# A change to a kernel

A Trainium2 kernel in Tile. Each change is traced through the code before it is run; then its result is given, and at the end why.

## The inputs

From the reference program:

~~~python
D_MODEL = 1024
BATCH = 1
SEQ = 256
DEPTH = 1
CHUNK = 64
N_META = 16
BLOCK = math.gcd(N_META, CHUNK)
N_MIXERS = 2
N_LAYERS_A = (DEPTH + N_MIXERS - 1) // N_MIXERS
N_LAYERS_B = DEPTH // N_MIXERS
EPS = 1e-6
D_FF = 2816
A_HEADS = 8
A_DK = D_MODEL // 2 // A_HEADS
A_DV = D_MODEL // A_HEADS
A_CONV = 4
A_QK = A_HEADS * A_DK
A_V = A_HEADS * A_DV
A_COLS = 2 * A_QK + 2 * A_V + 2 * A_HEADS
B_HEADS = 8
B_DK = 128
B_DV = D_MODEL // B_HEADS
B_F = B_HEADS * B_DK
B_I = B_HEADS * B_DV
B_COLS = 2 * B_F + 2 * B_I
DEPTH_2 = 2
N_A_LAYERS = DEPTH_2 // 2
N_B_LAYERS = DEPTH_2 - N_A_LAYERS
NEG_INF = -1e30
GDN_QK_HEADS = 8
GDN_V_HEADS = 16
GDN_HEAD_DIM = 128
GDN_QK_DIM = GDN_QK_HEADS * GDN_HEAD_DIM
GDN_V_DIM = GDN_V_HEADS * GDN_HEAD_DIM
GDN_CONV_DIM = 2 * GDN_QK_DIM + GDN_V_DIM
GDN_IN_DIM = GDN_CONV_DIM + GDN_V_DIM + 2 * GDN_V_HEADS
GDN_CONV_WIDTH = 4
GDN_CHUNK = 64
SWA_Q_HEADS = 16
SWA_KV_HEADS = 4
SWA_GROUP = SWA_Q_HEADS // SWA_KV_HEADS
SWA_WINDOW = 128
def setup_inputs(seed=0):
    out = dict(first_inputs(seed))
    for name, value in second_inputs(seed + 1).items():
        if name != "x":
            out[name + "_2"] = value
    return out
def setup_inputs(seed=0):
    import zlib
    import numpy as np
    out = dict(_drawn_inputs(seed))
    spreads = {}
    factors = {'a_conv_b': 3.451,
     'a_norm_w_2': 4.205,
     'a_out_norm_w_2': 6.774,
     'kv_norm_w_2': 8.0,
     'b_norm_w_2': 8.0,
     'b_sinks_2': 197.091,
     'ffn_norm_w_2': 4.184,
     'ffn_conv_b_2': 4.063,
     'final_norm_w_2': 22.533,
     'rel_bias_table_2': 3.201}
    for name, (base, spread) in spreads.items():
        noise = np.random.default_rng([zlib.crc32(name.encode()), seed]).standard_normal(out[name].shape)
        drawn = base * np.exp(spread * noise) if base else spread * noise
        out[name] = jnp.asarray(drawn.astype(out[name].dtype))
    for name, factor in factors.items():
        out[name] = (out[name] * factor).astype(out[name].dtype)
    return out
~~~

## The kernel

This version passes the check below. Parts that the changes do not touch are left out, as marked.

~~~python
import math
from contextlib import ExitStack, contextmanager
import numpy as np
import concourse.bass as bass
import concourse.tile as tile
from concourse import mybir
from concourse._compat import with_exitstack
F32 = mybir.dt.float32
F32R = mybir.dt.float32r
I32 = mybir.dt.int32
AF = mybir.ActivationFunctionType
ALU = mybir.AluOpType
AX = mybir.AxisListType
PSUM = bass.MemoryType.PSUM
DRAM = bass.MemoryType.DRAM
D = 1024
KD = 8
NM = 16
SEQ = 256
TT = NM + SEQ
KF = 22
EPS = 1e-6
NEG = -1e30
G_COL = 0
AC_W = 96
AC_B = AC_W + 32
GC_W = AC_B + 8
FC_W = GC_W + 128
FC_B = FC_W + 2 * 132
# ... lines 30 to 36 stand in the diff
K_TRI = 128
K_ML = 256
NKC = 512
class Weave:
    def __init__(self, pe, dve):
        self.pe, self.fill_dve = pe, dve
        self.now = self.dve = self.block = self.pool = 0.0
        self.done, self.fillers, self.chains, self.active, self.delayed = set(), [], [], [], []
        self.free = [0.0] * 8
    def mark(self, *name):
        self.done.add(name)
    def work(self, d, after=0.0):
        self.dve = max(self.dve, self.now + after) + d
        return self.dve
    def later(self, gen, t):
        self.delayed.append([t, gen])
    def gate(self, depth):
        while self.now < self.free[-depth]:
            yield self.free[-depth]
    def step(self):
        while self.fillers:
            try:
                r = next(self.fillers[0])
            except StopIteration:
                self.fillers.pop(0)
                return True
            self.block = 1e9
            if r is None:
                self.now += self.pe
                self.work(self.fill_dve)
                return True
            if isinstance(r, float):
                self.block = r
            return False
        self.block = 1e9
        return False
    def advance(self, c, pool):
        try:
            cost, lat, d = next(c[1])
            self.now += cost
            c[0] = (self.work(d) if d else self.now) + lat
        except StopIteration:
            pool.remove(c)
    def need(self, name):
        while name not in self.done:
            ready = [c for c in self.delayed if c[0] <= self.now]
            if ready:
                self.advance(ready[0], self.delayed)
            elif not self.step():
                self.now = min([c[0] for c in self.delayed] + [self.block])
    def run(self, conc):
        while self.chains or self.active or self.delayed or self.fillers:
            for c in list(self.chains):
                if len(self.active) < conc and all(d in self.done for d in c[0]):
                    self.active.append([self.now, c[1]])
                    self.chains.remove(c)
            pick = None
            for pool in (self.delayed, self.active):
                for c in pool:
                    if pick is None and c[0] <= self.now:
# ... lines 97 to 99 left out
            elif not self.step():
                self.now = min([c[0] for c in self.delayed + self.active] + [self.block])
@with_exitstack
def stack_kernel(ctx, tc, w, xt, cols, rows, gw, baw, rel, kc, kb, out):
    nc = tc.nc
    V, S, P_, T_ = nc.vector, nc.scalar, nc.gpsimd, nc.tensor
    const = ctx.enter_context(tc.tile_pool(name="const", bufs=1))
    wraw = ctx.enter_context(tc.tile_pool(name="wraw", bufs=4))
    wspl = ctx.enter_context(tc.tile_pool(name="wspl", bufs=5))
# ... lines 109 to 120 left out
    def after(first, then):
        tc.add_manual_dep(then.ins, first.ins.name,
                          mybir.DependencyInfo(mybir.DependencyClass.NoSync, mybir.DependencyReason.DATA),
                          reason="order")
    lastw, lastmm = [None], [None]
# ... lines 126 to 130 left out
    def load_half(u, raw=None):
        if raw is None:
            raw = whole.get(u)
            if raw is None:
                raw = wraw.tile([128, 1024], F32, name="raw", tag="raw")
            lastw[0] = nc.sync.dma_start(out=raw, in_=w[u // 2, :, (u % 2) * 1024:(u % 2) * 1024 + 1024])
# ... lines 137 to 140 left out
        hi = pool.tile([128, 1024], F32R, name="whi", tag="whi")
        lo = pool.tile([128, 1024], F32R, name="wlo", tag="wlo")
        for c in ((0, 512), (512, 1024)):
            S.copy(hi[:, c[0]:c[1]], raw[:, c[0]:c[1]])
# ... lines 145 to 149 left out
    def more_weights(first, tiles):
        with tc.tile_pool(name="wx", bufs=3) as pool:
            state["extra"], state["end"] = pool, (first + tiles) // 8
            yield
# ... lines 154 to 163 left out
    def wtile(base, i):
        t = base + i
        hf = t // 8
        u = hf
# ... lines 168 to 171 left out
        ahead(hf, u)
        hi, lo, _ = state["half"][hf]
# ... lines 174 to 182 left out
    raw0 = wraw.tile([128, 1024], F32, name="raw", tag="raw")
# ... lines 184 to 188 left out
    for u in range(1, 4):
        raws.append(wraw.tile([128, 1024], F32, name="raw", tag="raw"))
# ... lines 191 to 202 left out
    S.activation(out=dm0, in_=epsc[:, 0:1], func=AF.Silu)
# ... lines 204 to 245 left out
        V.tensor_scalar(out=t.bitcast(I32), in0=v.bitcast(I32), scalar1=1, scalar2=None,
                        op0=ALU.logical_shift_right)
        V.tensor_scalar(out=y.bitcast(I32), in0=t.bitcast(I32), scalar1=-1, scalar2=0x5f3759df,
                        op0=ALU.mult, op1=ALU.add)
# ... lines 250 to 255 left out
    def warm(ps, n, dep=None):
        for _ in range(n):
            ins = T_.matmul(ps[:, 0:128], ones, ones, start=True, stop=True)
            if dep is not None:
                after(dep, ins)
    class Norm:
# ... lines 262 to 266 left out
        def add(self, src, warm=True):
            a = self.acc[:, :self.T]
            if self.pe is not None:
                sq = wk.tile([128, TT], F32, name="sq", tag="sq", bufs=3)
                S.activation(out=sq[:, :self.T], in_=src, func=AF.Square)
# ... lines 272 to 275 left out
            elif self.n == 0:
                S.activation(out=a, in_=src, func=AF.Square)
            else:
                sq = wk.tile([128, TT], F32, name="sq", tag="sq", bufs=3)
                S.activation(out=sq[:, :self.T], in_=src, func=AF.Square)
# ... lines 281 to 288 left out
        def finish(self, half=False, act=True, fill=(0, 0)):
# ... lines 290 to 296 left out
            if pa is None:
                pa = ps_ax()
                for src in (self.acc, self.last):
                    for i, o in enumerate(offs):
                        ins = T_.matmul(pa[:, i:i + 1], src[:, o:o + 128], ones[:, 0:1],
                                        start=src is self.acc and i == 0, stop=src is self.last and i == n - 1)
                if fill[0]:
                    warm(pw, fill[0], ins)
# ... lines 305 to 314 left out
            for i, o in enumerate(offs):
                wd = NM if (T == TT and i == 0) else 128
                ins = T_.transpose(pb[:, o:o + wd], rt[:wd, i:i + 1].to_broadcast([wd, 128]), ident[:wd, :wd])
            if fill[1]:
                warm(pw, fill[1], ins)
            rb = wk.tile([128, TT], F32, name="rb", tag="rb", bufs=2)
            S.copy(rb[:, :T], pb[:, :T])
# ... lines 322 to 325 left out
        S.activation(out=xh[:, k, t0:], in_=hk, func=AF.Identity, scale=gcol(gi, k))
        V.scalar_tensor_tensor(out=xl[:, k, t0:], in0=hk, scalar=gcol(gi, k),
                               in1=xh[:, k, t0:].bitcast(F32), op0=ALU.mult, op1=ALU.subtract)
    def prep_full(k, gi, t0, rb):
# ... lines 330 to 332 left out
        V.scalar_tensor_tensor(out=xn[:, :T], in0=hk, scalar=gcol(gi, k), in1=rb[:, :T],
                               op0=ALU.mult, op1=ALU.mult)
        S.copy(xh[:, k, t0:], xn[:, :T])
        V.tensor_tensor(out=xl[:, k, t0:], in0=xn[:, :T], in1=xh[:, k, t0:].bitcast(F32), op=ALU.subtract)
# ... lines 337 to 341 left out
    def split(dh, dl, src):
        S.copy(dh, src)
        V.tensor_tensor(out=dl, in0=src, in1=dh.bitcast(F32), op=ALU.subtract)
    def down(base, kt, rhs, T, t0, post, fin, group=0, pss=None):
# ... lines 346 to 353 left out
        with tc.tile_pool(name="yg", bufs=1) as yp:
# ... lines 355 to 365 left out
    def ffn(base, T, t0, rb, conv, post, fin, group=4, gi=None):
        with tc.tile_pool(name="hid", bufs=1) as hp, more_weights(base, 66 * KD):
# ... lines 368 to 411 left out
    nc.gpsimd.dma_start(out=rowt, in_=bass.AP(tensor=rows.tensor, offset=rows.offset, ap=[[0, 128], [1, 64]]))
# ... lines 413 to 425 left out
    def lnsig(x, n, pool, dep=None):
        a = pool.tile([128, n], F32, name="lg_a")
        V.scalar_tensor_tensor(out=a, in0=x, scalar=-1.0, in1=x, op0=ALU.mult, op1=ALU.max)
        e = pool.tile([128, n], F32, name="lg_e")
        ins = S.activation(out=e, in_=a, func=AF.Exp, scale=-1.0)
        if dep is not None:
            after(dep, ins)
        V.tensor_scalar(out=a, in0=e, scalar1=2.0, scalar2=None, op0=ALU.add)
        V.reciprocal(a, a)
        y = pool.tile([128, n], F32, name="lg_y")
        V.tensor_tensor(out=y, in0=e, in1=a, op=ALU.mult)
        V.tensor_tensor(out=a, in0=y, in1=y, op=ALU.mult)
        V.tensor_scalar(out=e, in0=a, scalar1=1.0 / 17.0, scalar2=None, op0=ALU.mult)
        for d in (15, 13, 11, 9, 7, 5, 3):
            V.scalar_tensor_tensor(out=e, in0=e, scalar=1.0 / d, in1=a, op0=ALU.add, op1=ALU.mult)
        V.scalar_tensor_tensor(out=e, in0=e, scalar=1.0, in1=y, op0=ALU.add, op1=ALU.mult)
# ... lines 442 to 448 left out
    with tc.tile_pool(name="ml", bufs=1) as mp, tc.tile_pool(name="mw", bufs=2) as mq, more_weights(base, 32 * KD):
# ... lines 450 to 453 left out
        P_.memset(va[:, 0, :, 0:128], 0.0)
        P_.memset(va[:, :, :, 128:130], 1.0)
        wmt = [mp.tile([128, 256], F32, name=f"wm{i}") for i in range(4)]
        for t in wmt:
            P_.memset(t, 0.0)
# ... lines 459 to 474 left out
        def ev_v(m, ps):
# ... lines 476 to 481 left out
            S.copy(va[:, 1:3, m, 0:128], pt[:, 0:256].rearrange("p (a b) -> p a b", a=2))
            S.copy(va[:16, 0, m, 0:128], pt[:16, 256:384])
# ... lines 484 to 496 left out
        V.tensor_tensor(out=gr, in0=psg[:16, :TT], in1=rb[:16, :], op=ALU.mult)
# ... lines 498 to 502 left out
        V.tensor_tensor(out=g_sb, in0=pgt[:, 0:48].rearrange("p (a b) -> p a b", a=3),
                        in1=rowt[:, 0:16].unsqueeze(1).to_broadcast([128, 3, 16]), op=ALU.add)
# ... lines 505 to 509 left out
        V.tensor_scalar(out=fx, in0=fx, scalar1=0.0, scalar2=None, op0=ALU.min)
        V.scalar_tensor_tensor(out=lff, in0=lg, scalar=-2.0, in1=fx, op0=ALU.mult, op1=ALU.add)
# ... lines 512 to 523 left out
        V.scalar_tensor_tensor(out=G_[:16, 0, :], in0=psf[:16, 0:8], scalar=-1.0, in1=g_sb[:16, 0, 0:8],
                               op0=ALU.mult, op1=ALU.add)
        V.scalar_tensor_tensor(out=G_[:, 1:3, :], in0=psf[:, 8:24].rearrange("p (a b) -> p a b", a=2), scalar=-1.0,
                               in1=g_sb[:, 1:3, 0:8], op0=ALU.mult, op1=ALU.add)
# ... lines 528 to 536 left out
        V.tensor_tensor_scan(out=mt, data0=gt, data1=gt, initial=0.0, op0=ALU.max, op1=ALU.max)
# ... lines 538 to 545 left out
        def exp_after(ins):
            after(lastsilu[0], ins)
        def sc(hp):
# ... lines 549 to 551 left out
            for hd, pa in zip(hds, pas):
                for i in range(2):
                    T_.transpose(pa[:, i * 128:i * 128 + 128], M_[:, i, hd:hd + 1].to_broadcast([128, 128]), ident)
# ... lines 555 to 569 left out
                exp_after(S.activation(out=wm[:16], in_=pa[:16, 0:256], func=AF.Exp, scale=-1.0, bias=G_[:16, 0, hd:hd + 1]))
                V.scalar_tensor_tensor(out=wm[:16], in0=pa[:16, 256:512], scalar=0.125, in1=wm[:16], op0=ALU.mult,
                                       op1=ALU.mult)
                V.scalar_tensor_tensor(out=wx, in0=pq[:, 0:384], scalar=0.125, in1=wx, op0=ALU.mult, op1=ALU.mult)
                wms[hd], wxs[hd] = wm, wx
        def num(hd):
            wm, wx = wms.pop(hd), wxs.pop(hd)
            pn = ps_mm()
            T_.matmul(pn[:, 0:130], wm[:, 0:128], va[:, 0, hd, :], start=True, stop=False)
            T_.matmul(pn[:, 0:130], wx[:, 0:128], va[:, 1, hd, :], start=False, stop=True)
            T_.matmul(pn[:, 256:386], wm[:, 128:256], va[:, 0, hd, :], start=True, stop=False)
            T_.matmul(pn[:, 256:386], wx[:, 128:256], va[:, 1, hd, :], start=False, stop=False)
            T_.matmul(pn[:, 256:386], wx[:, 256:384], va[:, 2, hd, :], start=False, stop=True)
            pnv = pn.rearrange("p (a b) -> p a b", a=2)
            dn = sm.tile([128, 2], F32, name="dn", tag="dn")
            V.tensor_copy(dn, pnv[:, :, 128])
            V.scalar_tensor_tensor(out=dn, in0=dn, scalar=-1.0, in1=dn, op0=ALU.mult, op1=ALU.max)
            V.scalar_tensor_tensor(out=dn, in0=dn, scalar=2.0, in1=em[:, :, hd], op0=ALU.mult, op1=ALU.max)
            V.reciprocal(dn, dn)
            hb = mq.tile([128, 2, 128], F32, name="hb", tag="hb")
            for i in range(2):
                S.activation(out=hb[:, i, :], in_=pnv[:, i, 0:128], func=AF.Copy, scale=dn[:, i:i + 1])
            pns[hd] = hb
        def fin_head(hd):
            hb = pns.pop(hd)
            pt = ps_ax()
            for i in range(2):
                T_.transpose(pt[:, i * 128:i * 128 + 128], hb[:, i, :], ident)
            y = mq.tile([128, 256], F32, name="my", tag="my")
            V.scalar_tensor_tensor(out=y, in0=ogs.pop(hd), scalar=1.0, in1=pt[:, 0:256], op0=ALU.add, op1=ALU.mult)
            split(hh[:, hd, :], hl[:, hd, :], y)
        def ogp(m):
            ps = proj_m(base, ogpos[m], KD, xrhs(NM), SEQ)
            t = wk.tile([128, TT], F32, name="ot", tag="fu0", bufs=3)
            V.tensor_tensor(out=t[:, :SEQ], in0=ps, in1=rb[:, NM:], op=ALU.mult)
            og = mq.tile([128, SEQ], F32, name="og", tag="og", bufs=6)
            S.activation(out=og, in_=t[:, :SEQ], func=AF.Tanh, scale=0.5)
            ogs[m] = og
        for i in range(4):
            kqp(4 + i)
            ogp(i)
        em = mp.tile([128, 2, 8], F32, name="em")
        V.tensor_tensor(out=em, in0=F_, in1=M_, op=ALU.add)
        exp_after(S.activation(out=em, in_=em, func=AF.Exp, scale=-1.0))
        V.tensor_scalar(out=em, in0=em, scalar1=2.0, scalar2=None, op0=ALU.mult)
        sc(0)
        for i in range(8):
            num(i)
            if i % 2 == 0:
                ogp(4 + i // 2)
                if i < 6:
                    sc(i // 2 + 1)
            if i:
                fin_head(i - 1)
        fin_head(7)
        base += 24 * KD
        down(base, 8, lambda k: (hh[:, k, :], hl[:, k, :]), SEQ, NM, (3, False), fin, group=4)
        base += 8 * KD
    _, rb = n2.finish()
# ... lines 629 to 635 stand in the diff
    gx_ = gvp.tile([128, 4096], F32, name="gx", tag="Vn")
    xg = gx_[:, 0:2048].rearrange("p (k t) -> p k t", k=KD)
    u0 = base // 8 + 66
    whole.update({u0: gx_[:, 2048:3072], u0 + 1: gx_[:, 3072:4096], u0 + 2: None, u0 + 3: None})
    def fin(m):
        S.activation(out=xg[:, m, :], in_=h[:, m, NM:], func=AF.Identity, scale=gcol(6, m))
        if m == 0:
            n3.append(Norm(SEQ, True))
        n3[0].add(h[:, m, NM:])
    ffn(base, SEQ, NM, rb, None, (5, True), fin)
    base += 66 * KD
    _, rb = n3[0].finish()
    n4 = Norm(SEQ)
    with tc.tile_pool(name="gd", bufs=1) as gp, tc.tile_pool(name="gw", bufs=2) as gq:
        def unit():
            return gp.tile([128, SEQ], F32, name="u1k", tag="u1k", bufs=55)
        def unit_r():
            return gp.tile([128, SEQ], F32R, name="u1k", tag="u1k", bufs=55)
        Vn = gvp.tile([128, 2, 16, 128], F32, name="Vn", tag="Vn")
        bat = unit()
        nc.gpsimd.dma_start(out=bat, in_=baw.rearrange("p a b -> p (a b)"))
        pss = ps_mm("mm")
        qT, kT = {}, {}
        def conv4(c, ps, scaled=True):
            if not scaled:
                zr = wk.tile([128, TT], F32, name="zr", tag="sq", bufs=3)[:, :SEQ]
                V.tensor_tensor(out=zr, in0=ps, in1=rb[:, :SEQ], op=ALU.mult)
                ps = zr
            wc = lambda tap: colt[:, GC_W + tap * 32 + c:GC_W + tap * 32 + c + 1]
            y = wk.tile([128, TT], F32, name="gy", tag="fu0", bufs=3)[:, :SEQ]
            S.activation(out=y, in_=ps, func=AF.Copy, scale=wc(3))
            for d in (1, 2, 3):
                V.scalar_tensor_tensor(out=y[:, d:], in0=ps[:, :SEQ - d], scalar=wc(3 - d), in1=y[:, d:],
                                       op0=ALU.mult, op1=ALU.add)
            return y
        pos = {km: i for i, km in enumerate(GD_ORDER)}
        fill = Weave(pe=0.32, dve=0.14)
        nfill = [0]
        def ps_fill(late):
            if not late:
                return ps_mm()
            nfill[0] += 1
            return ps_mm("st") if nfill[0] % 3 else ps_ax()
        tanh0 = [None]
        def tanh_silu(dst, y):
            t = wk.tile([128, TT], F32, name="vs", tag="fu1", bufs=2)[:, :SEQ]
            tanh0[0] = S.activation(out=t, in_=y, func=AF.Tanh, scale=0.5)
            V.scalar_tensor_tensor(out=dst, in0=t, scalar=1.0, in1=y, op0=ALU.add, op1=ALU.mult)
        def ev_qk(m, ps):
            y = conv4((m + 8) % 16, ps, m >= 4)
            dst = unit()
            (kT if m < 8 else qT)[m % 8] = dst
            tanh_silu(dst, y)
            t = fill.work(1.2 if m >= 4 else 1.55)
            fill.free.append(t)
            fill.later(sumsq(m, dst), fill.work(0.34, t + 0.6 - fill.now) + 0.3)
        def sumsq(m, src):
            sq = wk.tile([128, TT], F32, name="sq", tag="sq", bufs=3)
            S.activation(out=sq[:, :SEQ], in_=src, func=AF.Square)
            yield 0.0, 1.0, 0.0
# ... lines 696 to 698 left out
            fill.mark("q", m)
            yield 0.43, 0.0, 0.0
        def qkp(m):
            late = ("g",) in fill.done
            yield from fill.gate(3)
            ps = ps_fill(late)[:, :SEQ]
            b0 = base + pos["kq"[m // 8], m % 8] * KD
            for k in range(KD):
                mm3(ps, wtile(b0, k), xrhs(NM)(k), k == 0, k == KD - 1)
                yield
            ev_qk(m, ps)
        def vp(m):
            late = ("g",) in fill.done
            yield from fill.gate(3)
            ps = ps_fill(late)[:, :SEQ]
            b0 = base + pos["v", m] * KD
            for k in range(KD):
                mm3(ps, wtile(b0, k), xrhs(NM)(k), k == 0, k == KD - 1)
                yield
# ... lines 718 to 720 left out
            fill.free.append(t)
            fill.later(vt(m, y), fill.work(0.34, t + 0.6 - fill.now) + 0.3)
        def vt(m, y):
            while ("n",) not in fill.done:
                yield 0.0, 0.5, 0.0
# ... lines 726 to 731 left out
            fill.mark("v", m)
            yield 0.43, 0.0, 0.0
        bar = gp.tile([32, SEQ], F32, name="bar")
        bab = gp.tile([128, 2, 32], F32, name="bab")
# ... lines 736 to 748 left out
        def gates():
            yield 0.0, 0.8, 0.0
# ... lines 751 to 754 left out
            yield 0.2, 0.3, 0.2
            fill.mark("b")
        ssk = gp.tile([128, 2, 8], F32, name="ssk")
        nq2 = gp.tile([128, 2, 8], F32, name="nq2")
        nk = gp.tile([128, 2, 8], F32, name="nk")
        nkh = gp.tile([128, 2, 8], F32, name="nkh")
        rk2 = gp.tile([128, 2, 8], F32, name="rk2")
        ax_ = gp.tile([128, 2, 16], F32, name="ax_")
        ea = gp.tile([128, 16], F32, name="ea")
        gg = gp.tile([128, 2, 16], F32, name="gg")
        bt = gp.tile([128, 2, 16], F32, name="bt")
        cc = gp.tile([128, 2, 16], F32, name="cc")
        cn = gp.tile([128, 2, 16], F32, name="cn")
        gc = gp.tile([128, 2, 16], F32, name="gc")
        gx = gp.tile([128, 16], F32, name="gx")
        def norms():
# ... lines 771 to 773 left out
            rk = rsqrt_dve(sskf, 16, gp)
# ... lines 775 to 777 left out
            fill.mark("n")
            yield 0.0, 0.0, 2.4
        def norms_q():
# ... lines 781 to 783 left out
            yield 0.0, 0.0, 0.1
            fill.mark("nq")
        def gates2():
            V.tensor_tensor(out=ax_, in0=bab[:, :, 16:32],
                            in1=rowt[:, 16:32].unsqueeze(1).to_broadcast([128, 2, 16]), op=ALU.add)
            axf = ax_.rearrange("p a b -> p (a b)")
            lg = lnsig(axf, 32, gp)
            V.tensor_scalar(out=axf, in0=axf, scalar1=0.0, scalar2=None, op0=ALU.max)
            V.scalar_tensor_tensor(out=axf, in0=lg, scalar=2.0, in1=axf, op0=ALU.mult, op1=ALU.add)
            after(tanh0[0], S.activation(out=ea, in_=rowt[:, 32:48], func=AF.Exp))
            V.scalar_tensor_tensor(out=gg, in0=ax_, scalar=-1.0, in1=ea.unsqueeze(1).to_broadcast([128, 2, 16]),
# ... lines 795 to 799 left out
            for i in range(2):
                V.tensor_tensor(out=cc[:, i, :].rearrange("p (a b) -> p a b", b=2),
                                in0=bt[:, i, :].rearrange("p (a b) -> p a b", b=2),
                                in1=rk2[:, i, :].unsqueeze(2).to_broadcast([128, 8, 2]), op=ALU.mult)
            V.tensor_scalar(out=cn, in0=cc, scalar1=-1.0, scalar2=None, op0=ALU.mult)
            yield 0.0, 1.5, 3.6
# ... lines 806 to 811 left out
            yield 0.3, 0.3, 0.2
            fill.mark("g")
        N21, A, zs, hhs, hls = {}, {}, {}, {}, {}
        def urows(g):
            t = ud[g // 16]
            return bass.AP(tensor=t.tensor, offset=t.offset + (g % 16) * UG, ap=[[128, 128], [UG, 2], [1, 128]])
        def zp(m):
            yield from fill.gate(3)
            ps = ps_fill(True)[:, :SEQ]
            b0 = base + pos["z", m] * KD
            for k in range(KD):
                mm3(ps, wtile(b0, k), xrhs(NM)(k), k == 0, k == KD - 1)
                yield
            t = wk.tile([128, TT], F32, name="zt", tag="fu1", bufs=2)[:, :SEQ]
            S.activation(out=t, in_=ps, func=AF.Tanh, scale=0.5)
            z = unit()
            V.scalar_tensor_tensor(out=z, in0=t, scalar=1.0, in1=ps, op0=ALU.add, op1=ALU.mult)
            zs[m] = z
            fill.free.append(fill.work(0.34, 0.7))
            fill.mark("z", m)
        def stage1(q8):
            kt, qt = kT.pop(q8), qT.pop(q8)
            pk = ps_mm("mm")
            T_.matmul(pk[:, 0:256], kt[:, 0:128], kt, start=True, stop=True)
            T_.matmul(pk[:, 256:384], kt[:, 128:256], kt[:, 128:256], start=True, stop=True)
            pq = ps_mm("mm")
            T_.matmul(pq[:, 0:256], kt[:, 0:128], qt, start=True, stop=True)
            T_.matmul(pq[:, 256:384], kt[:, 128:256], qt[:, 128:256], start=True, stop=True)
            pqm = gq.tile([128, 2, 128], F32, name="pqm", tag="pqm", bufs=1)
            V.tensor_tensor(out=pqm, in0=pq[:, 0:384].rearrange("p (a b) -> p a b", a=3)[:, 0:3:2, :],
                            in1=tri.unsqueeze(1).to_broadcast([128, 2, 128]), op=ALU.mult)
            U, A[q8], N21[q8] = [unit(), unit()], [unit(), unit(), unit()], unit()
            pgs = ps_mm("mm")
            for j in range(2):
                vh = 2 * q8 + j
                pg = pgs[:, j * 256:j * 256 + 256]
                for i in range(2):
                    T_.transpose(pg[:, i * 128:i * 128 + 128], gc[:, i, vh:vh + 1].to_broadcast([128, 128]), ident)
                dc = gq.tile([128, 384], F32, name="dc", tag="dc", bufs=2)
                for i in range(2):
                    S.activation(out=dc[:, i * 256:i * 256 + 128], in_=pg[:, i * 128:i * 128 + 128], func=AF.Relu,
                                 scale=-1.0, bias=gc[:, i, vh:vh + 1])
                S.activation(out=dc[:, 128:256], in_=pg[:, 128:256], func=AF.Exp, bias=gx[:, vh:vh + 1])
                dv = dc.rearrange("p (a b) -> p a b", a=3)[:, 0:3:2, :]
                S.activation(out=dv, in_=dv, func=AF.Exp, scale=-1.0)
                for i in range(2):
                    V.scalar_tensor_tensor(out=U[j][:, i * 128:i * 128 + 128], in0=pk[:, i * 256:i * 256 + 128],
                                           scalar=cn[:, i, vh:vh + 1], in1=dc[:, i * 256:i * 256 + 128],
                                           op0=ALU.mult, op1=ALU.mult)
                t = fill.work(0.8)
                fill.later(ustore(q8, j, U[j]), t + 0.5)
                V.tensor_tensor(out=N21[q8][:, j * 128:j * 128 + 128], in0=pk[:, 128:256], in1=dc[:, 128:256],
                                op=ALU.mult)
                V.tensor_tensor(out=A[q8][2][:, j * 128:j * 128 + 128], in0=pq[:, 128:256], in1=dc[:, 128:256],
                                op=ALU.mult)
                V.tensor_tensor(out=A[q8][j].rearrange("p (a b) -> p a b", a=2), in0=pqm, in1=dv, op=ALU.mult)
                fill.work(1.1)
                yield 0.86, 0.3, 0.0
        stored = [0]
        def ustore(q8, j, u):
# ... lines 872 to 878 stand in the diff
                while ("q", 8 + q8) not in fill.done:
# ... lines 880 to 914 stand in the diff
            u = [unit(), unit()]
            for j in range(2):
                nc.sync.dma_start(out=u[j], in_=urows(4 * q8 + 2 * j))
# ... lines 918 to 939 stand in the diff
            r32 = unit()[:, 0:128].rearrange("p (g n) -> p g n", g=4)
            pr = ps_mm("mm")
            for b in (0, 64):
                for g in range(4):
                    ins = T_.matmul(pr[b + 32:b + 64, g * 32:g * 32 + 32], us(g, b, 32, b + 32, 32), X[b:b + 32, g, b:b + 32],
                                    start=True, stop=True)
# ... lines 946 to 952 stand in the diff
                for g in range(4):
                    T_.matmul(px[b:b + 32, g * 32:g * 32 + 32], r32[b + 32:b + 64, g, :],
                              Y[b + 32:b + 64, g, b + 32:b + 64], start=True, stop=True)
                for g in range(4 if b == 0 else 0):
                    T_.matmul(px[b + 32:b + 64, g * 32:g * 32 + 32], Y[b + 32:b + 64, g, b + 32:b + 64],
                              r32[b + 32:b + 64, g, :], start=True, stop=True)
# ... lines 959 to 971 stand in the diff
                T_.matmul(px[0:64, g * 64:g * 64 + 64], r64[64:128, g, :], Y[64:128, g, 64:128], start=True, stop=True)
            V.tensor_copy(Y[0:64, :, 64:128], px[0:64, 0:256].rearrange("p (g n) -> p g n", g=4))
            yield 0.43, 0.4, 0.3
            yield from solve(q8, Y)
        def solve(q8, Y):
            n21 = N21.pop(q8)
            pcs = [unit(), unit()]
            pc = [pcs[g // 2][:, (g % 2) * 128:(g % 2) * 128 + 128] for g in range(4)]
            fill.need(("v", 2 * q8))
            fill.need(("v", 2 * q8 + 1))
            pw = ps_mm("mm")
            for j in range(2):
                vh = 2 * q8 + j
                T_.matmul(pw[:, j * 128:j * 128 + 128], Y[:, 2 * j], Vn[:, 0, vh, :], start=True, stop=True)
                S.activation(out=pc[2 * j], in_=pw[:, j * 128:j * 128 + 128], func=AF.Copy,
                             scale=cc[:, 0, vh:vh + 1])
            yield 0.43, 1.0, 0.0
            pw2 = ps_mm("mm")
            for j in range(2):
                T_.matmul(pw2[:, j * 128:j * 128 + 128], n21[:, j * 128:j * 128 + 128], pc[2 * j],
                          start=True, stop=True)
            V.tensor_tensor(out=Vn[:, 1, 2 * q8:2 * q8 + 2, :], in0=Vn[:, 1, 2 * q8:2 * q8 + 2, :],
                            in1=pw2[:, 0:256].rearrange("p (a b) -> p a b", a=2), op=ALU.subtract)
            yield 0.43, 0.4, 0.34
            pw3 = ps_mm("mm")
            for j in range(2):
                vh = 2 * q8 + j
                T_.matmul(pw3[:, j * 128:j * 128 + 128], Y[:, 2 * j + 1], Vn[:, 1, vh, :], start=True, stop=True)
                S.activation(out=pc[2 * j + 1], in_=pw3[:, j * 128:j * 128 + 128], func=AF.Copy,
                             scale=cc[:, 1, vh:vh + 1])
            yield 0.43, 1.0, 0.0
            yield from outp(q8, pc)
        def outp(q8, pc):
            aa = A.pop(q8)
            po = ps_mm("mm")
            ss = sm.tile([128, 4], F32, name="ss", tag="ss")
            for j in range(2):
                o0 = j * 256
                T_.matmul(po[:, o0:o0 + 128], aa[j][:, 0:128], pc[2 * j], start=True, stop=True)
                T_.matmul(po[:, o0 + 128:o0 + 256], aa[2][:, j * 128:j * 128 + 128], pc[2 * j], start=True, stop=False)
                T_.matmul(po[:, o0 + 128:o0 + 256], aa[j][:, 128:256], pc[2 * j + 1],
                          start=False, stop=True)
            obs = [unit(), unit()]
            ob = [obs[g // 2][:, (g % 2) * 128:(g % 2) * 128 + 128] for g in range(4)]
            for g in range(4):
                S.activation(out=ob[g], in_=po[:, g * 128:g * 128 + 128], func=AF.Square,
                             accum_out=ss[:, g:g + 1])
            rv = sm.tile([128, 4], F32, name="rv", tag="rv")
            V.scalar_tensor_tensor(out=rv.rearrange("p (j i) -> p j i", j=2),
                                   in0=ss.rearrange("p (j i) -> p j i", j=2), scalar=4.0 / 128.0,
                                   in1=nq2[:, :, q8].unsqueeze(1).to_broadcast([128, 2, 2]),
                                   op0=ALU.mult, op1=ALU.add)
            ro = rsqrt_dve(rv, 4, sm)
            for g in range(4):
                S.activation(out=ob[g], in_=po[:, g * 128:g * 128 + 128], func=AF.Copy, scale=ro[:, g:g + 1])
            yield 1.28, 2.7, 1.2
            pt = ps_mm("mm")
            for g in range(4):
                T_.transpose(pt[:, g * 128:g * 128 + 128], ob[g], ident)
            for j in range(2):
                vh = 2 * q8 + j
                fill.need(("z", vh))
                y = gq.tile([128, 256], F32, name="gyo", tag="gyo", bufs=1)
                V.scalar_tensor_tensor(out=y, in0=pt[:, j * 256:j * 256 + 256], scalar=colt[:, WO_C:WO_C + 1],
                                       in1=zs.pop(vh), op0=ALU.mult, op1=ALU.mult)
                hhs[vh], hls[vh] = unit_r(), unit_r()
                split(hhs[vh], hls[vh], y)
            yield 0.85, 0.8, 1.5
            fill.mark("h", q8)
        base_o = base + 48 * KD
        def op_all():
            while any(("v", m) not in fill.done for m in range(16)):
                yield ("v",)
            acc = [ps_mm("st"), ps_mm("st"), ps_ax(), ps_ax()]
            pss = [acc[j // 2][:, (j % 2) * SEQ:(j % 2) * SEQ + SEQ] for j in range(KD)]
            for k in range(16):
                while ("h", k // 2) not in fill.done:
                    yield ("h", k // 2)
                for j in range(KD):
                    mm3(pss[j], wtile(base_o, KD * k + j), (hhs[k], hls[k]), k == 0 and j % 2 == 0, k == 15 and j % 2 == 1)
                    yield
            for j in range(KD):
                ev_o(j, pss[j])
        def ev_o(m, ps):
            V.tensor_tensor(out=h[:, m, NM:], in0=ps, in1=h[:, m, NM:], op=ALU.add)
            prep(m, 9, NM)
            n4.add(h[:, m, NM:])
        first()
        gen = {"k": qkp, "q": lambda m: qkp(8 + m), "v": vp, "z": zp}
        fill.fillers = [gen[kind](m) for kind, m in GD_ORDER[4:]] + [op_all()]
        fill.chains = [([("q", 4)], gates()), ([("q", m) for m in range(8)], norms()),
                       ([("q", m) for m in range(8, 16)], norms_q()), ([("n",), ("b",)], gates2()),
                       ([("g",)], front(0)), ([("s", 0)], invert(0)), ([("f", 0)], front(1)),
# ... lines 1065 to 1072 stand in the diff
    gv.close()
    _, rb = n4.finish()
    n5 = Norm(SEQ)
    def fin(m):
        prep(m, 7, NM)
        n5.add(h[:, m, NM:])
    bctx = ctx.enter_context(ExitStack())
    bp = bctx.enter_context(tc.tile_pool(name="bias", bufs=1))
    relt = bp.tile([32, 16], F32, name="relt")
    kbt = bp.tile([33, 384], F32, name="kbt")
    msk = bp.tile([16, 384], F32, name="msk")
    bv = bp.tile([16, 384], F32, name="bv")
    Tb = bp.tile([128, 16, 256], F32, name="Tb")
    bvd = gdr.tile([16, 16, 384], F32, name="bvd")
    def bias_in():
        nc.gpsimd.dma_start(out=relt, in_=rel)
        nc.gpsimd.dma_start(out=kbt, in_=kb)
        nc.gpsimd.dma_start(out=msk, in_=bass.AP(tensor=kb.tensor, offset=kb.offset + 32 * 384, ap=[[0, 16], [1, 384]]))
    def bias_rows():
        pb = ps_ax()
        T_.matmul(pb[:16, 0:384], relt, kbt[:32, :], start=True, stop=True)
        V.tensor_tensor(out=bv, in0=pb[:16, 0:384], in1=msk, op=ALU.add)
        nc.gpsimd.dma_start(out=bvd.rearrange("q h x -> h q x"), in_=bv.unsqueeze(1).to_broadcast([16, 16, 384]))
    pace = bp.tile([128, 16], F32, name="pace")
    def bias_tile(a):
        P_.tensor_copy(pace[:, a:a + 1], newest[0].bitcast(F32))
        nc.gpsimd.dma_start(out=Tb[8 * a:8 * a + 8], in_=bass.AP(
            tensor=bvd.tensor, offset=bvd.offset + (a % 2) * 8 * (16 * 384 - 1) + 127 - 16 * (a // 2), ap=[[16 * 384 - 1, 8], [384, 16], [1, 256]]))
    background[:] = [bias_in, lambda: None, bias_rows, lambda: None]
    for a in range(16):
        background += [lambda a=a: bias_tile(a)]
    ffn(base, SEQ, NM, rb, 0, None, fin, gi=9)
    base += 66 * KD
    rt, rb = n5.finish()
    n6 = Norm(SEQ)
    def fin(m):
        prep(m, 10, NM)
        n6.add(h[:, m, NM:])
    with more_weights(base, 20 * KD), tc.tile_pool(name="at", bufs=1) as ap_, tc.tile_pool(name="aw", bufs=2) as aq:
        kk = ap_.tile([128, 2, SEQ], F32, name="kk")
        vt = ap_.tile([128, 2, 256], F32, name="vt")
        hh = ap_.tile([128, 8, SEQ], F32R, name="ahh")
        hl = ap_.tile([128, 8, SEQ], F32R, name="ahl")
        def ev_kv(m, ps):
            if m < 2:
                V.tensor_tensor(out=kk[:, m, :], in0=ps, in1=rb[:, :SEQ], op=ALU.mult)
            else:
                t = wk.tile([128, TT], F32, name="vtt", tag="fu0", bufs=3)[:, :SEQ]
                S.copy(t, ps)
                pt = ps_ax()
                for i in range(2):
                    T_.transpose(pt[:, i * 128:i * 128 + 128], t[:, i * 128:i * 128 + 128], ident)
                for i in range(2):
                    S.activation(out=vt[:, i, (m - 2) * 128:(m - 2) * 128 + 128], in_=pt[:, i * 128:i * 128 + 128],
                                 func=AF.Copy, scale=rt[:, i:i + 1])
        proj(base, 4, KD, xrhs(NM), SEQ, ev_kv, group=4)
        base += 4 * KD
        for k in range(KD):
            prep(k, 8, NM)
        qts, pts = {}, {}
# ... lines 1133 to 1137 left out
        def hq_of(m, hf):
            return (m if m < 4 else m + 4) + 4 * hf
        def sco(m):
# ... lines 1141 to 1144 left out
            for c0, c1, i, n in ((0, 128, 0, 128), (128, 384, 1, 256)):
                for hf in range(2):
                    pr = slice(64 * hf, 64 * hf + 64)
                    T_.matmul(pq[hf][:, c0:c1], qt[pr, 128 * i:128 * i + 128], kk[pr, (h0 + 4 * hf) // 8, 0:n],
                              start=True, stop=True)
            for hf in range(2):
                hq, ps_ = h0 + 4 * hf, pq[hf]
# ... lines 1152 to 1156 left out
                V.reduce_max(out=mx[:, hf, 0:1], in_=s[:, 0:128], axis=AX.X)
                V.reduce_max(out=mx[:, hf, 1:2], in_=s[:, 128:384], axis=AX.X)
                ss.append(s)
# ... lines 1160 to 1162 left out
            for hf in range(2):
                hq = h0 + 4 * hf
                sk = rowt[:, 48 + hq:49 + hq]
                s = ss[hf]
                V.tensor_scalar(out=nm[:, hf, :], in0=mx[:, hf, :], scalar1=sk, scalar2=-1.0,
                                op0=ALU.max, op1=ALU.mult)
                S.activation(out=s[:, 0:128], in_=s[:, 0:128], func=AF.Exp, bias=nm[:, hf, 0:1],
                             accum_out=dn[:, hf, 0:1])
                S.activation(out=s[:, 128:384], in_=s[:, 128:384], func=AF.Exp, bias=nm[:, hf, 1:2],
                             accum_out=dn[:, hf, 1:2])
                S.activation(out=es[:, hf, :], in_=nm[:, hf, :], func=AF.Exp, bias=sk)
# ... lines 1174 to 1176 left out
        def pv(m):
            ss, dn = pts.pop(m)
            pTs = []
            for hf in range(2):
                pt = ps_ax()
                for i in range(3):
                    T_.transpose(pt[:, i * 128:i * 128 + 128], ss[hf][:, i * 128:i * 128 + 128], ident)
                pT = aq.tile([128, 384], F32, name="pT", tag="pT", bufs=3)
                S.copy(pT, pt[:, 0:384])
                pTs.append(pT)
            po = ps_mm("mm" if m >= 6 else None)
            for hf in range(2):
                kv = hq_of(m, hf) // 4
                v0 = vt[:, 0, kv * 64:kv * 64 + 64]
                v1 = vt[:, 1, kv * 64:kv * 64 + 64]
                pT = pTs[hf]
                o0 = hf * 64
# ... lines 1194 to 1196 left out
            on = aq.tile([128, 256], F32, name="on", tag="on", bufs=2)
            V.tensor_tensor(out=on.rearrange("p (n f d) -> p n f d", n=2, f=2),
                            in0=po[:, 0:256].rearrange("p (n f d) -> p n f d", n=2, f=2),
                            in1=dn.rearrange("p f n -> p n f").unsqueeze(3).to_broadcast([128, 2, 2, 64]),
                            op=ALU.mult)
            px = ps_ax()
            for i in range(2):
                T_.transpose(px[:, i * 128:i * 128 + 128], on[:, i * 128:i * 128 + 128], ident)
            S.copy(hh[:, m, :], px[:, 0:256])
            V.tensor_tensor(out=hl[:, m, :], in0=px[:, 0:256], in1=hh[:, m, :].bitcast(F32), op=ALU.subtract)
# ... lines 1207 to 1227 left out
    with tc.tile_pool(name="fo", bufs=1) as fp:
# ... lines 1229 to 1232 left out
        for k in (0, 1, 2, 3, 6, 7):
            V.scalar_tensor_tensor(out=o[k // 2][:, k % 2, :], in0=h[:, k, NM:], scalar=gcol(11, k), in1=n7.pb[:, :SEQ],
                                   op0=ALU.mult, op1=ALU.mult)
            if k < 2:
                P_.tensor_tensor(out=o[2][:, k, :], in0=o[2][:, k, :], in1=rb[:, :SEQ], op=ALU.mult)
# ... lines 1238 to 1320 left out
~~~

## The check

Each version is built for the chip and then run in the instruction-level simulator with its race detector on. The run must end, and the outputs must be finite and agree with the reference within bounds. A version can fail by a data race, a semaphore race, a deadlock, NaN or inf, wrong values, a read of memory that it has not written, or a refusal by the build. The simulator fills memory that was never written with NaN and refuses most reads of bytes that still belong to an earlier tile. Tile gives a tile its slot at its first write; tiles of one tag take their slots in the order in which the code first writes them, while other ready work may be reordered; a deadlock over slots is found when the kernel is built.

## Change 1, to the kernel above

~~~diff
--- before.py
+++ after.py
@@ -30,7 +30,7 @@
 WO_C = FC_B + 88
 NCOL = WO_C + 1
 LOOK = 3
-INVERT_COST = 55.0
+INVERT_COST = 34.0
 GD_ORDER = [(kind, m) for kind, a, b in (("k", 0, 8), ("q", 0, 4), ("z", 0, 8), ("q", 4, 8), ("z", 8, 16), ("v", 0, 16))
             for m in range(a, b)]
 K_ID = 0
@@ -629,7 +629,7 @@
     gdr = ctx.enter_context(tc.tile_pool(name="gdr", bufs=1, space=DRAM))
     UG = 4 * 129 * 32
     ud = [gdr.tile([16, UG], F32, name=f"ud{i}") for i in range(2)]
-    xyd = [gdr.tile([64, 32, 64], F32, name=f"xyd{i}") for i in range(2)]
+    xyd = [gdr.tile([2, 64, 2, 512], F32, name=f"xyd{i}") for i in range(2)]
     n3 = []
     gv = ctx.enter_context(ExitStack())
     gvp = gv.enter_context(tc.tile_pool(name="gv", bufs=1))
@@ -872,7 +872,11 @@
             (nc.gpsimd if q8 < 4 else nc.scalar).dma_start(out=urows(4 * q8 + 2 * j), in_=u)
             stored[0] += 1
             if stored[0] % 8 == 0:
-                fill.mark("s", stored[0] // 8 - 1)
+                hf = stored[0] // 8 - 1
+                yield 0.0, 4.0, 0.0
+                bload(2 * hf)
+                bload(2 * hf + 1)
+                fill.mark("s", hf)
             yield 0.0, 0.0, 0.0
         def front(hf):
             for q8 in range(4 * hf, 4 * hf + 4):
@@ -880,35 +884,42 @@
                     yield 0.0, 0.5, 0.0
                 yield from stage1(q8)
             fill.mark("f", hf)
-        B = gp.tile([128, 32, 32], F32, name="B", tag="B")
-        Z = gp.tile([128, 32, 32, 2], F32, name="Z", tag="Z")
-        P_.memset(Z, 0.0)
-        P_.memset(Z.rearrange("p a b t -> p (a b t)")[:, 0:2048:66], 1.0)
-        tmp = gp.tile([128, 256], F32, name="tmp")
+        Bs = [gp.tile([128, 32, 32], F32, name=f"B{i}", tag=f"B{i}") for i in range(2)]
+        Zs = [gp.tile([128, 1024], F32, name=f"Z{i}", tag=f"Z{i}") for i in range(2)]
+        for z in Zs:
+            P_.memset(z, 0.0)
+            for par in range(2):
+                P_.memset(z[64 * par:64 * par + 64, 16 * par:512:33], 1.0)
+        tmp = gp.tile([128, 144], F32, name="tmp")
         lastinv = [None]
-        xyt = [gp.tile([128, 4, 256], F32, name=f"XY{i}") for i in range(3)]
+        xyt = [gp.tile([128, 2, 4, 128], F32, name=f"XY{i}") for i in range(2)]
         for t in xyt:
             P_.memset(t, 0.0)
+        def bload(q):
+            for par in range(2):
+                p0 = 64 * par + 32 * (q % 2)
+                (nc.gpsimd if q < 2 and par == 0 else nc.scalar).dma_start(out=Bs[q // 2][p0:p0 + 32], in_=bass.AP(
+                    tensor=ud[q // 2].tensor, offset=ud[q // 2].offset + 32 * (q % 2) * 129 * 32,
+                    ap=[[129 * 32, 32], [128, 32], [1, 32]]))
         def invert(hf):
-            p0 = 64 * hf
-            pr = slice(p0, p0 + 64)
-            X, Y = Z[pr, :, :, 0], Z[pr, :, :, 1]
-            nc.gpsimd.dma_start(out=B[pr], in_=bass.AP(tensor=ud[hf].tensor, offset=ud[hf].offset,
-                                                     ap=[[129 * 32, 64], [128, 32], [1, 32]]))
+            B, z = Bs[hf], Zs[hf]
+            X = z[:, 0:512].rearrange("p (i c) -> p i c", c=16)
+            Y = z[:, 512:1024].rearrange("p (c i) -> p c i", c=16)
             first = None
             for i in range(31):
-                n = 31 - i
-                t = tmp[pr, 0:n * (i + 1)].rearrange("p (r j) -> p r j", r=n)
-                ins = P_.tensor_tensor(out=t, in0=X[:, i, 0:i + 1].unsqueeze(1).to_broadcast([64, n, i + 1]),
-                                 in1=B[pr, i, i + 1:32].unsqueeze(2).to_broadcast([64, n, i + 1]), op=ALU.mult)
+                n, w = 31 - i, i // 2 + 1
+                t = tmp[:, 0:n * w].rearrange("p (r j) -> p r j", r=n)
+                ins = P_.tensor_tensor(out=t, in0=X[:, i, 0:w].unsqueeze(1).to_broadcast([128, n, w]),
+                                 in1=B[:, i, i + 1:32].unsqueeze(2).to_broadcast([128, n, w]), op=ALU.mult)
                 if first is None and lastinv[0] is not None:
                     after(lastinv[0], ins)
                 first = ins
-                P_.tensor_tensor(out=X[:, i + 1:32, 0:i + 1], in0=X[:, i + 1:32, 0:i + 1], in1=t, op=ALU.add)
-            lastinv[0] = P_.tensor_copy(Y, X.rearrange("p i j -> p j i"))
-            nc.gpsimd.dma_start(out=xyd[hf], in_=Z[pr].rearrange("p a b t -> p a (b t)"))
-            fill.pool = max(fill.pool, fill.now + 6.0) + INVERT_COST
-            yield 0.0, fill.pool + 6.0 - fill.now, 0.0
+                P_.tensor_tensor(out=X[:, i + 1:32, 0:w], in0=X[:, i + 1:32, 0:w], in1=t, op=ALU.add)
+            lastinv[0] = P_.tensor_copy(Y, X.rearrange("p i c -> p c i"))
+            for par in range(2):
+                nc.gpsimd.dma_start(out=xyd[hf][par], in_=z[64 * par:64 * par + 64].rearrange("p (t e) -> p t e", t=2))
+            fill.pool = max(fill.pool, fill.now + 8.0) + INVERT_COST
+            yield 0.0, fill.pool + (15.0, 9.0)[hf] - fill.now, 0.0
             fill.mark("i", hf)
         turn = [0.0]
         def levels(q8):
@@ -918,22 +929,26 @@
             t = max(fill.now, turn[0])
             turn[0] = t + 5.0
             yield 0.0, t - fill.now, 0.0
-            if q8 < 6:
-                XY = xyt[q8 % 3]
-            elif q8 == 6:
-                XY = gp.tile([128, 4, 256], F32, name="XY", tag="B")
-                P_.memset(XY, 0.0)
+            if q8 in (0, 1, 6, 7):
+                XY = xyt[q8 % 2]
             else:
-                XY = gp.tile([128, 2048], F32, name="XY", tag="Z")[:, 0:1024].rearrange("p (g c) -> p g c", g=4)
-                P_.memset(XY, 0.0)
+                XY = gp.tile([128, 2, 4, 128], F32, name="XY", tag=("B0", "Z0", "B1", "Z1")[q8 - 2])
+                (V if q8 < 4 else P_).memset(XY, 0.0)
             src = xyd[q8 // 4]
+            def part(par, a, t, ap):
+                return bass.AP(tensor=src.tensor, offset=src.offset + (par * 64 + 16 * (q8 % 4) + a) * 1024 + t * 512, ap=ap)
             for a in range(4):
-                ins = nc.sync.dma_start(out=XY[32 * a:32 * a + 32, :, 64 * a:64 * a + 64], in_=bass.AP(
-                    tensor=src.tensor, offset=src.offset + (16 * (q8 % 4) + a) * 2048,
-                    ap=[[64, 32], [4 * 2048, 4], [1, 64]]))
-                after(lastw[0], ins)
-            xyv = XY.rearrange("p g (c t) -> p g c t", t=2)
-            X, Y = xyv[:, :, :, 0], xyv[:, :, :, 1]
+                r0 = 32 * a
+                for par in range(2):
+                    c0 = r0 + 16 * par
+                    if a < 3:
+                        ins = nc.sync.dma_start(out=XY[r0:r0 + 32, 0, :, c0:c0 + 16],
+                                                in_=part(par, a, 0, [[16, 32], [4 * 1024, 4], [1, 16]]))
+                        after(lastw[0], ins)
+                    ins = nc.sync.dma_start(out=XY[r0 + par:r0 + 32:2, 1, :, r0:r0 + 32],
+                                            in_=part(par, a, 1, [[32, 16], [4 * 1024, 4], [1, 32]]))
+                    after(lastw[0], ins)
+            X, Y = XY[:, 0], XY[:, 1]
             yield 0.0, 3.0, 0.0
             def us(g, r0, nr, c0, ncl):
                 return u[g // 2][r0:r0 + nr, (g % 2) * 128 + c0:(g % 2) * 128 + c0 + ncl]
@@ -946,7 +961,8 @@
                     if b == 0 and g == 0:
                         after(lastmm[0], ins)
             for b in (32, 96):
-                S.copy(r32[b:b + 32], pr[b:b + 32, 0:128].rearrange("p (g n) -> p g n", g=4))
+                S.copy(r32[b:b + 32].rearrange("p g (c t) -> p g c t", t=2),
+                       pr[b:b + 32, 0:128].rearrange("p (g t c) -> p g c t", g=4, t=2))
             yield 0.5, 0.9, 0.0
             px = ps_mm("mm")
             for b in (0, 64):
@@ -959,13 +975,15 @@
             for b in (0, 64):
                 V.tensor_copy(Y[b:b + 32, :, b + 32:b + 64], px[b:b + 32, 0:128].rearrange("p (g n) -> p g n", g=4))
                 if b == 0:
-                    V.tensor_copy(X[32:64, :, 0:32], px[32:64, 0:128].rearrange("p (g n) -> p g n", g=4))
+                    V.tensor_copy(X[32:64, :, 0:32].rearrange("p g (t c) -> p g c t", t=2),
+                                  px[32:64, 0:128].rearrange("p (g c t) -> p g c t", g=4, t=2))
             yield 1.0, 0.4, 0.8
             r64 = unit().rearrange("p (g n) -> p g n", g=4)
             pr = ps_mm("mm")
             for g in range(4):
                 T_.matmul(pr[64:128, g * 64:g * 64 + 64], us(g, 0, 64, 64, 64), X[0:64, g, 0:64], start=True, stop=True)
-            S.copy(r64[64:128], pr[64:128, 0:256].rearrange("p (g n) -> p g n", g=4))
+            S.copy(r64[64:128].rearrange("p g (b c t) -> p (g b) c t", b=2, t=2),
+                   pr[64:128, 0:256].rearrange("p (g b t c) -> p (g b) c t", g=4, b=2, t=2))
             yield 0.43, 0.7, 0.0
             px = ps_mm("mm")
             for g in range(4):
@@ -1065,8 +1083,8 @@
                        ([("s", 1), ("s", 0)], invert(1))]
         for q8 in range(8):
             cond = [("i", q8 // 4)]
-            if 3 <= q8 < 6:
-                cond.append(("h", q8 - 3))
+            if q8 >= 6:
+                cond.append(("h", q8 - 6))
             fill.chains.append((cond, levels(q8)))
         fill.run(6)
         base += 64 * KD
~~~

### Trace

1. Hunks in order.
 - `INVERT_COST` 55 → 34: it moves emission times in `Weave` only.
 - `xyd` becomes [2, 64, 2, 512] (parity, block, X/Y, element).
 - `ustore`: a 4.0 pause, two `bload` calls, then mark `("s", hf)`.
 - `B`, `Z`, `tmp`, `xyt`: tags B0, B1, Z0, Z1, two `xyt` tiles, a 144-wide `tmp`; `invert` runs on 128 partitions, half the columns per parity.
 - `levels`: new XY choice, parity loads, X and Y as separate planes.
 - Four PSUM evacuations permute columns.
 - Chain conditions: the wait on `("h", q8 - 3)` for 3..5 goes; `("h", q8 - 6)` for 6 and 7 comes.

2. Inversion indices. X[i, c] holds column j = 2c + par. The ones lie at `16 * par:512:33`: par 0 gives 0..495, par 1 gives 16..511, 16 each, and 16(2c+par)+c = 33c+16par. At i = 0, w = 1, n = 31. At i = 14, 17·8 = 136; at i = 16, 15·9 = 135; at i = 30, 1·16. The maximum 136 fits 144. For par 1 and even i, the extra column c = i/2 is j = i+1, where X[i] is still zero, so it adds nothing. `P_.memset` fills Z before this. The operands are SBUF, legal for GpSimd, and each core stays in its own partitions.

3. Does `bload` place the right blocks, and before use? q = 0, 1 fill B0 partitions 0–31, 64–95, then 32–63, 96–127; q = 2, 3 do the same for B1. Block 32·(q%2) has stride 129·32. All 128 partitions are written, and `fill.mark("s", hf)` comes after both calls, so `invert` is emitted later.

4. `xyd` addressing. Writes put parity par, block p at (64·par + p)·1024. `part` starts at (par·64 + 16(q8%4) + a)·1024 + 512t and steps 4·1024 over g, so block 16(q8%4)+4g+a is read. X lands in columns r0+16par+c. Y lands in rows r0+par, step 2, 16 rows, through dim 0 of the pattern. X for a = 3 is not loaded, and only X[0:32], X[64:96] and X[0:64, 0:64] are read.

5. Permutations. r32 reads g·32+16t+c and writes 2c+t: natural order. px is natural; X[32:64, 0:32] is written back at 16t+c, matching the loaded blocks. r64 reads (g b t c) and writes (g b c t), natural again, against Y, which is natural throughout. The strides merge, (64, 32) into one step of 32. Values agree with the formula.

6. XY storage. q8 = 0, 1, 6, 7 use `xyt`; parts never written stay zero, and 6 and 7 wait for `("h", 0)`, `("h", 1)`. q8 = 2, 3 take B0, Z0 after `("i", 0)`; 4, 5 take B1, Z1 after `("i", 1)`. Each old tile's accessors are emitted before the new tile. Both kinds are 4096 bytes per partition. Space: old 4+8+1+12 KiB against new 8+8+0.56+8, slightly smaller.

7. The removed condition also limited how many levels start together. Is the tag `u1k`, `bufs=55`, still enough? In `levels` the first lines are `u = [unit(), unit()]` and its `nc.sync.dma_start`; line 917 is that DMA and line 918 is `t = max(fill.now, turn[0])`. The stagger of 5.0 therefore comes after these two tiles are taken.

8. Persistent units once both fronts and all z are emitted: `A[q8]` 3 and `N21[q8]` 1, times 8, is 32; `zs` 16. Together 48. kT, qT, U and `bat` are free by then. N21 is released in `solve`, A and zs in `outp`.

9. Before the change, `("i", 0)` admitted levels 0, 1, 2: 6 tiles, 54. One r32 makes 55, exactly the pool. Level 0's r32 is read by px before r64 is asked for, and the u tiles follow after r64's matmul, so that version moves on.

10. After the change, `("i", 0)` admits levels 0, 1, 2, 3. `fill.run(6)` allows it: with `invert(1)` active that is five. `run` admits every satisfied chain at one `now` and advances ready chains before `step`, so all four first advances emit together: 8 tiles, 48 + 8 = 56.

11. Are all z emitted by then? Each filler costs 8·0.32 = 2.56 µs. k4–k7 and q0–q3 end near 21; gates and stage1(0..3) bring f0 near 35 and s0 near 42 with the new pause. `invert(0)` sets pool to 42+8+34 = 84, and `("i", 0)` follows 15 later, near 99. Between 35 and 99, less about 7 for front(1), about 22 fillers run, plus two or three z earlier. z0–7, q4–7, z8–15 need 20, so they end near 86. DVE work of about 1.5 per filler plus 15 for front(1) comes close to that budget but fits. Front(1) ends near 70. The margin is an estimate, some ten µs.

12. Can a slot come free? `u[1]` of level 3 is the 56th live tile. The other 55 are A, N21, zs and seven u tiles. Their last reads follow r32 of their level: u is read for pr and again for r64; N21, A and zs in `solve` and `outp`. r32 is a later tile of the same tag, so it is first written after level 3's tile. Level 3 waits for a slot, and every release waits behind r32. That is a cycle over slots, found when the kernel is built.

13. Remaining places. DRAM tracking of `ud` and `xyd` goes through the same `bass.AP` route. Lines 718–720 and 726–731 are left out and could hold further units, which would only raise the count. The 4-D evacuations stay at partition plus three free dims.

14. Weighing: layout, permutation and reuse of B and Z close. The slot count does not: four simultaneous levels ask for 56 of 55. It rests on the estimated timeline for the last z; were at least two z late, the first u pair would free in time. The forecast is a build-time deadlock over `u1k`.

Verdict before the run: it deadlocks (chance of passing: 32 in 100).

### Result

The version deadlocked.

~~~text
DeadlockException: Deadlock detected!
Tile u1k_8839 (needed by I-8841, InstDMACopy from kernel.py::928) is waiting for a slot of tag 'u1k' (without tag= or offset=, a tile's tag is its name) of pool 'gd' (bufs=55); all of that tag's slots are held by u1k_7411, u1k_7457, u1k_7497, u1k_7520, u1k_7521, u1k_7522, u1k_7523, u1k_7565, u1k_7566, u1k_7567, u1k_7568, u1k_7611, u1k_7612, u1k_7613, u1k_7614, u1k_7657, u1k_7658, u1k_7659, u1k_7660, u1k_7692, u1k_7729, u1k_7767, u1k_7805, u1k_7910, u1k_8031, u1k_8032, u1k_8033, u1k_8034, u1k_8107, u1k_8108, u1k_8109, u1k_8110, u1k_8208, u1k_8209, u1k_8210, u1k_8211, u1k_8243, u1k_8279, u1k_832 [cut]
Tile whi_10417 (needed by I-10419, InstTensorCopy from kernel.py::144) is waiting for a slot of tag 'whi' (without tag= or offset=, a tile's tag is its name) of pool 'wspl' (bufs=5); all of that tag's slots are held by whi_10091, whi_10131, whi_10297, whi_10333, whi_9907.
Tile raw_10556 (needed by I-10557, InstDMACopy from kernel.py::136) is waiting for a slot of tag 'raw' (without tag= or offset=, a tile's tag is its name) of pool 'wraw' (bufs=4); all of that tag's slots are held by raw_10415, raw_10463, raw_10494, raw_10525.
If the tiles on a line above must be live at the same time, raise bufs= for their tag or give some of them another tag.
  line 1333, in kernel: with tile.TileContext(nc) as tc:
~~~

## Trying a fix

Steps 10 and 12 found this: `u1k_8839`, asked for by the `u[j]` DMA at line 928, meets 55 held slots of `gd` (list cut). The `whi` and `raw` lines likely follow from it. A repair must cap levels in flight and take `u` after the stagger.

~~~diff
--- before.py
+++ after.py
@@ -924,10 +924,10 @@
         turn = [0.0]
         def levels(q8):
+            t = max(fill.now, turn[0])
+            turn[0] = t + 5.0
+            yield 0.0, t - fill.now, 0.0
             u = [unit(), unit()]
             for j in range(2):
                 nc.sync.dma_start(out=u[j], in_=urows(4 * q8 + 2 * j))
-            t = max(fill.now, turn[0])
-            turn[0] = t + 5.0
-            yield 0.0, t - fill.now, 0.0
             if q8 in (0, 1, 6, 7):
                 XY = xyt[q8 % 2]
@@ -1084,6 +1084,6 @@
         for q8 in range(8):
             cond = [("i", q8 // 4)]
-            if q8 >= 6:
-                cond.append(("h", q8 - 6))
+            if q8 >= 3:
+                cond.append(("h", q8 - 3))
             fill.chains.append((cond, levels(q8)))
         fill.run(6)
~~~

Each level from 3 on waits for the level three before it, so at most three are in flight, and the stagger spreads their `u` pairs. From 48 units, two overlapping pairs and one r32 make 53. For 6 and 7 the new wait implies `("h", 0)` and `("h", 1)`, so `xyt` reuse stays safe. Space is unchanged. Left-out value code may hold a few units more, and a fault in the new layout could still show. Chance of passing: 80 in 100.

The patched version passed the check.

The run confirms that three levels in flight, with `u` taken after the stagger, fit the 55 slots; the patched version was not run on a chip. It cures the fault but probably adds more order than needed: the wait of levels 3 to 5 returns beside the moved `u`, giving up the four-level overlap that the change allowed, and levels 6 and 7 now wait for `("h", 3)` and `("h", 4)` instead of `("h", 0)` and `("h", 1)`. That a repair must both cap the levels and move `u` is not shown: the first kernel passed with `u` taken before the stagger. Neither hunk was tested alone. The total of 53 rests on estimated timing and leaves out `r64` and the tiles that `solve` and `outp` take, so it is not a peak.

## Why change 1 failed

The rule is in the check's text: tiles of one tag are first written in code order, so a tile that waits for a slot also holds back every later tile of that tag, here the `r32` that each release lies behind. Before the change `u` already came before the pause; the condition `("h", q8 - 3)` on levels 3 to 5 kept the pairs taken together after `("i", 0)` at three.

On a chip. The build stops while the instructions are being ordered, so no program exists and nothing reaches a chip.

The trace in hindsight. Steps 7 to 10 and 12 decided it. Which copy of the pair waited is not settled: line 928 is the copy into `u[j]` for both, so `u[1]` of the fourth level in step 12 is a count, not something the message prints.

Step 2 is false in "each core stays in its own partitions" for the setup: `P_.memset(z[64 * par:64 * par + 64, ...])` with `par` 1 starts at partition 64, so core 0 serves 64 to 79, which core 4 filled in `P_.memset(z, 0.0)`. The `tensor_tensor` loop starts at partition 0 and fits the claim. The patched version leaves these lines as they are.

Step 11 was an estimate, and step 10 leaned on left-out lines of `run`. The deadlock settles the doubt in step 14: enough tiles of the tag were live. It does not tell `zs` from further tiles in the left-out value code.

To carry over. When a change removes a condition that limited how many generators start together, count the tiles of the shared tag that each takes before its first pause, add the long-lived ones, and compare with `bufs`, leaving room for the next tile of that tag that must be written before any is released.
